# Transformer layers with gated branches, sparse attention and feed-forward, on one core

A Trainium2 kernel in raw Bass, and a series of changes to it. Each change is traced through the code, then its result is given.

The kernel streams weight tiles by DMA into the four slots of `raw`; ScalarE and VectorE split each tile into `whi` and `wlo`, and `three` multiplies the halves on TensorE in three products. Each of these three engines has a `Line` that counts its own increments, so a mark is a semaphore with a value and `wait` compares against it; `used`, `free`, `hi` and `lo` count tiles and PSUM banks in the same manner. In `block2`, `Attention.run` goes through 16 steps of (i, j, ab); a step uses banks `M[2 * ab]` and `M[2 * ab + 1]`, so neighbouring steps alternate between two bank pairs and two sets of buffers. Scores, maxima, exponentials, weights, turn and values of a step are chained by the marks in `scored`, `exped`, `scaled`, `turned`, `copied`, `out` and `freed`. Independent matrix products wait as closures in `p.fillers`, and `fill` emits them between the steps.

## The inputs

The reference program's inputs, by name, type and shape:

~~~text
x: float32 [1, 256, 1024]
c: float32 [1, 1024]
ctx: float32 [1, 256, 1024]
c_ctx: float32 [1024]
ada_w: float32 [2, 1024, 3072]
ada_b: float32 [2, 3072]
norm_pre: float32 [2, 1024]
norm_post: float32 [2, 1024]
w_in: float32 [2, 1024, 8704]
da_lambda: float32 [2, 4, 64]
da_subln: float32 [2, 128]
hy_short_w: float32 [2, 3, 1536]
hy_short_b: float32 [2, 1536]
hy_f_w1: float32 [2, 33, 64]
hy_f_b1: float32 [2, 64]
hy_f_w2: float32 [2, 64, 64]
hy_f_b2: float32 [2, 64]
hy_f_w3: float32 [2, 64, 1024]
hy_f_freq: float32 [2, 2, 64]
hy_bias: float32 [2, 512]
gm_ln_g: float32 [2, 512]
gm_ln_b: float32 [2, 512]
gm_ws: float32 [2, 8, 128, 128]
gm_bs: float32 [2, 8, 128]
w_branch: float32 [2, 3, 512, 1024]
w_out: float32 [2, 1024, 1024]
p_2: float32 [1, 1, 256, 256]
positions_2: int32 [1, 256]
g_mix_2: float32 [1, 1024]
w_in_2: float32 [1, 1024, 4888]
nsa_q_gain_2: float32 [1, 64]
nsa_kc_gain_2: float32 [1, 64]
nsa_ks_gain_2: float32 [1, 64]
nsa_kw_gain_2: float32 [1, 64]
nsa_pe_k_2: float32 [1, 32, 64]
nsa_pe_v_2: float32 [1, 32, 64]
nsa_ck_w1_2: float32 [1, 2048, 256]
nsa_ck_w2_2: float32 [1, 256, 64]
nsa_cv_w1_2: float32 [1, 2048, 256]
nsa_cv_w2_2: float32 [1, 256, 64]
moba_q_gain_2: float32 [1, 64]
moba_k_gain_2: float32 [1, 64]
w_up_nsa_2: float32 [1, 512, 1024]
w_up_moba_2: float32 [1, 512, 1024]
w_out_2: float32 [1, 1024, 1024]
g_ffn_2: float32 [1, 1024]
w_ffn_in_2: float32 [1, 1024, 5632]
w_ffn_out_2: float32 [1, 2816, 1024]
g_ple_2: float32 [1, 1024]
w_ple_gate_2: float32 [1, 1024, 1024]
w_ple_proj_2: float32 [1, 256, 1024]
~~~

## The kernel

This version passes the check below. Parts that the changes do not touch are left out, as marked.

~~~python
import math
from contextlib import ExitStack, contextmanager
import numpy as np
import concourse.bass as bass
from concourse import mybir
F32 = mybir.dt.float32
F32R = mybir.dt.float32r
I32 = mybir.dt.int32
ACT = mybir.ActivationFunctionType
ALU = mybir.AluOpType
AXX = mybir.AxisListType.X
P = 128
D = 1024
KT = D // P
TOK = 256
ALL = 2 * TOK
BR = 512
BT = BR // P
HEADS = 4
DEPTH = 2
EPS = 1e-6
RAW = 4
SPLIT = 4
AHEAD = 2
D_FF = 2816
FT = D_FF // P
NCMP = 15
NEG = -1e30
TWO_PI = 2.0 * math.pi
MAGIC = 1.5 * 2.0 ** 23
LAYER_TILES = 24 + 4 + 4 + 4 + 12 + 4 + 4 + 12 + 36 + 8
TILES = DEPTH * LAYER_TILES + 8 + 8 + 4 + 4 + 4 + 4 + 24 + 8 + 2 * FT + FT + 8 + 2
# ... lines 33 to 41 left out
    def __init__(self, sem):
        self.sem, self.off, self.sym = sem, 0, None
    def value(self, k=0):
        v = self.off + k
        return v if self.sym is None else self.sym + v
class Line:
    def __init__(self, eng, sem):
        self.eng, self.count = eng, Count(sem)
    def mark(self, ins):
        ins.then_inc(self.count.sem, 1)
        self.count.off += 1
        return (self.count, self.count.value())
    def wait(self, *marks):
        for m in marks:
            if m is not None:
                self.eng.wait_ge(m[0].sem, m[1])
    def last(self):
        return (self.count, self.count.value())
    def settle(self):
        self.eng.wait_ge(self.count.sem, self.count.value())
class SquareSum:
    def __init__(self, p, n, tiles=KT):
        self.p, self.n, self.tiles, self.k = p, n, tiles, 0
        self.late, self.read = None, [None, None]
# ... lines 66 to 72 left out
    def flush(self):
        if self.late:
            p, (k, a) = self.p, self.late
            p.pe.wait(a)
            self.read[k % 2] = p.pe.mark(p.nc.tensor.matmul(p.M[0][:, 0:self.n], p.mean_all, p.tmp[:, k % 2, 0:self.n], start=(k == 0), stop=(k == self.tiles - 1)))
            self.late = None
    def finish(self):
        self.flush()
        p = self.p
        return p.rsqrt(p.tmp[:, 2, 0:self.n], p.M[0][:, 0:self.n], self.read[(self.tiles - 1) % 2])
class Program:
    def __init__(self, nc, ctx, ins, out):
# ... lines 85 to 87 left out
        self.pe = Line(nc.tensor, self.sem("pe"))
        self.hi = Count(self.sem("tile_hi"))
        self.lo = Count(self.sem("tile_lo"))
        self.used = Count(self.sem("tile_used"))
        self.free = Count(self.sem("bank_free"))
        self.arrived = [self.sem(f"tile_arrived{r}") for r in range(RAW)]
        self.split_at = 0
        self.sym_tile = None
        self.loads = {}
        self.fillers = []
        self.ready = None
        self.G = [ctx.enter_context(nc.psum_tensor(f"gemm_bank{i}", [P, 512], F32)) for i in range(4)]
        self.M = [ctx.enter_context(nc.psum_tensor(f"misc_bank{i}", [P, 512], F32)) for i in range(4)]
        sb = self.sb
        self.raw = sb("raw", [P, RAW, 1024])
        self.whi = sb("whi", [P, SPLIT, 1024], F32R)
        self.wlo = sb("wlo", [P, SPLIT, 1024], F32R)
        self.x = sb("x", [P, KT, ALL])
        self.hhi = sb("hhi", [P, KT, ALL], F32R)
        self.hlo = sb("hlo", [P, KT, ALL], F32R)
        at = nc.sbuf_base
        self.arena = sb("arena", [P, 24, ALL])
        self.arena_r = nc.alloc_sbuf_tensor_at("arena_r", [P, 24, ALL], F32R, offset=at)
        at = nc.sbuf_base
        self.y = sb("y", [P, 12, ALL])
        self.y_r = nc.alloc_sbuf_tensor_at("y_r", [P, 12, ALL], F32R, offset=at)
        self.tmp = sb("tmp", [P, 5, ALL])
        self.kre, self.kim = self.y[:, 8:10, :], self.y[:, 10:12, :]
        self.wt = self.y[:, 4:6, :].rearrange("p a (b q) -> p (a b) q", q=TOK)
        self.stat = sb("stat", [P, 40])
        self.hy_rs = sb("hy_rs", [P, BT])
    def sem(self, name):
        return self.ctx.enter_context(self.nc.semaphore(name))
    def sb(self, name, shape, dt=F32):
        return self.ctx.enter_context(self.nc.sbuf_tensor(name, shape, dt))
    def load(self, name, dst=None, src=None, dt=F32, eng=None):
        src = self.ins[name] if src is None else src
        if dst is None:
            dst = self.sb(name + "_sb", list(src.shape), dt)[:]
        s = self.sem("in_" + name)
# ... lines 128 to 130 left out
    def need(self, line, *names):
        for n in names:
            line.eng.wait_ge(self.loads[n][1], 16)
    @contextmanager
    def roll(self, n, **step):
        counts = {"act": self.act.count, "dve": self.dve.count, "pe": self.pe.count, "tile": self.used, "bank": self.free}
        start = {k: c.off for k, c in counts.items()}
        hi0, split0 = self.hi.off, self.split_at
        assert step["tile"] % SPLIT == 0 and step.get("bank", 0) % 4 == 0
        eng = (mybir.EngineType.PE, mybir.EngineType.Activation, mybir.EngineType.DVE)
        with self.nc.Fori(0, n, 1, engines=eng) as i:
            for k, c in counts.items():
                c.sym = i * step.get(k, 0) if step.get(k, 0) else None
            self.sym_tile = i * step["tile"]
            self.turns = n
            yield i
        for k, c in counts.items():
            assert c.off == start[k] + step.get(k, 0), (k, c.off - start[k], step.get(k, 0))
            c.off = start[k] + n * step.get(k, 0)
            c.sym = None
        self.split_at = split0 + n * step["tile"]
        self.sym_tile = None
    def plus(self, v):
        return v if self.sym_tile is None else self.sym_tile + v
    def fill(self, n=1):
        while n and self.fillers:
            self.fillers.pop(0)()
            n -= 1
    def stream(self):
        sp, w, s_lo = self.nc.sync, self.ins["stream"], self.lo.sem
        for r in range(RAW):
            sp.dma_start(self.raw[:, r, :], w[r]).then_inc(self.arrived[r], 16)
        turns, rest = divmod(TILES - RAW, RAW)
        with sp.Fori(0, turns, 1) as i:
            for r in range(RAW):
                sp.wait_ge(s_lo, i * RAW + (r + 1))
                sp.dma_start(self.raw[:, r, :], w[i * RAW + (RAW + r)]).then_inc(self.arrived[r], 16)
        for r in range(rest):
            sp.wait_ge(s_lo, turns * RAW + r + 1)
            sp.dma_start(self.raw[:, r, :], w[turns * RAW + RAW + r]).then_inc(self.arrived[r], 16)
    def split(self):
        if self.sym_tile is None and self.split_at >= TILES:
            return
        t, act, dve = self.split_at, self.nc.scalar, self.nc.vector
        self.split_at += 1
        r, s = t % RAW, t % SPLIT
        turn = self.plus(t - r) if self.sym_tile is not None else t - r
        act.wait_ge(self.arrived[r], turn * (16 // RAW) + 16)
        if t >= SPLIT:
            act.wait_ge(self.used.sem, self.plus(t - SPLIT + 1))
        act.activation(self.whi[:, s, :], self.raw[:, r, :], ACT.Copy).then_inc(self.hi.sem, 1)
        dve.wait_ge(self.hi.sem, self.plus(t + 1))
        dve.tensor_tensor(self.wlo[:, s, :], self.raw[:, r, :], self.whi[:, s, :].bitcast(F32), ALU.subtract).then_inc(self.lo.sem, 1)
    def tile(self, products):
        self.split()
        t = self.used.off
        self.nc.tensor.wait_ge(self.lo.sem, self.plus(t + 1))
        s = t % SPLIT
        last = products(self.whi[:, s, :], self.wlo[:, s, :])
        last.then_inc(self.used.sem, 1)
        self.used.off += 1
        return (self.used, self.used.value())
    def bank(self):
        e = self.free.off
        if e >= 4:
            self.nc.tensor.wait_ge(self.free.sem, self.free.value(-3))
        return self.G[e % 4]
    def release(self, ins):
        ins.then_inc(self.free.sem, 1)
        self.free.off += 1
        return (self.free, self.free.value())
    def three(self, out, w_hi, w_lo, r_hi, r_lo, first, last):
        mm = self.nc.tensor.matmul
        mm(out, w_lo, r_hi, start=first, stop=False)
        mm(out, w_hi, r_lo, start=False, stop=False)
        return mm(out, w_hi, r_hi, start=False, stop=last)
    def feature_tile(self, n, rhs=None, col=0, nk=KT, bank=None):
        r_hi, r_lo = rhs or (self.hhi, self.hlo)
        def products(hi, lo):
            for k in range(nk):
                if self.ready:
                    self.pe.wait(self.ready[k])
                c = slice(col + k * P, col + (k + 1) * P)
                m = self.three(bank[:, 0:n], hi[:, c], lo[:, c], r_hi[:, k, 0:n], r_lo[:, k, 0:n], k == 0, k == nk - 1)
# ... lines 215 to 217 left out
    def token_gemm(self, ntt, evacuate, width=512):
        banks = []
        def one(g):
            def run():
                if g == 0:
                    for j in range(ntt):
                        self.nc.tensor.wait_ge(self.free.sem, self.free.value(j - 3))
                        banks.append(self.G[(self.free.off + j) % 4])
                def products(hi, lo):
                    for kk in range(2):
                        k = 2 * g + kk
                        c = slice(kk * 512, kk * 512 + width)
                        for j in range(ntt):
                            tk = slice(j * P, (j + 1) * P)
                            m = self.three(banks[j][:, 0:width], self.hhi[:, k, tk], self.hlo[:, k, tk], hi[:, c], lo[:, c], k == 0, k == KT - 1)
                    return m
                u = self.tile(products)
                if g == 3:
                    self.act.wait(u)
                    for j in range(ntt):
                        self.release(evacuate(j, banks[j]))
            return run
        return [one(g) for g in range(4)]
    def feature_gemm(self, tiles, n, evacuate):
        def one(j):
            def run():
                b = self.bank()
                u = self.tile(self.feature_tile(n, bank=b))
                self.release(evacuate(j, b, u))
            return run
        return [one(j) for j in range(tiles)]
    def halves(self, hi, lo, src, scale=1.0, waits=()):
        self.act.wait(*waits)
        a = self.act.mark(self.nc.scalar.activation(hi, src, ACT.Copy, scale=scale))
        self.dve.wait(a)
        return self.dve.mark(self.nc.vector.scalar_tensor_tensor(lo, src, scale, hi.bitcast(F32), ALU.mult, ALU.subtract))
# ... lines 254 to 264 left out
        def go(ins):
            dve.mark(ins)
            dve.settle()
# ... lines 268 to 317 left out
    def modulation_gemm(self, l, rows):
        nc, act, pe, dve = self.nc, self.act, self.pe, self.dve
        banks = []
        def one(c, k):
            def run():
                if k == 0:
                    if c == 0:
                        pe.wait(self.cond_mark)
                    banks.clear()
                    for j in range(2):
                        if self.free.off + j >= 4:
                            nc.tensor.wait_ge(self.free.sem, self.free.value(j - 3))
                        banks.append(self.G[(self.free.off + j) % 4])
                def products(hi, lo):
                    for j in range(2):
                        m = self.three(banks[j][0:2, :], self.chi[:, k, :], self.clo[:, k, :], hi[:, j * 512:(j + 1) * 512], lo[:, j * 512:(j + 1) * 512], k == 0, k == KT - 1)
                    return m
                u = self.tile(products)
                if k == KT - 1:
                    act.wait(u)
                    if c:
                        act.wait(self.turned)
                    for j in range(2):
                        done = self.release(nc.scalar.activation(rows[:, j, :], banks[j][0:2, :], ACT.Copy))
                    b = self.bank()
                    pe.wait(done)
                    for m in range(8):
                        t = nc.tensor.transpose(b[:, 2 * m:2 * m + 2], rows[:, m // 4, (m % 4) * P:(m % 4 + 1) * P], self.ident[0:2, 0:2])
                    self.turned = pe.mark(t)
                    dve.wait(self.turned)
                    self.release(nc.vector.tensor_copy(self.mods[l][:, 8 * c:8 * c + 8, :], b[:, 0:16].rearrange("p (m s) -> p m s", s=2)))
            return run
# ... lines 350 to 356 left out
        def bc(name, n):
            return self.loads[name][0].unsqueeze(2).broadcast_to([P, n, 2])
# ... lines 359 to 363 left out
    def make_h(self, n, scaled, shift, r_mark):
# ... lines 365 to 370 left out
        for k in range(KT + 1):
            if k < KT:
                t = self.tmp[:, slots[k % 4], 0:n]
                if k >= 4:
                    dve.wait(ready[k - 4])
                scaled(k, t)
                marks[k] = dve.last()
# ... lines 378 to 402 left out
        def scaled(k, t):
            for s in range(2):
                c = slice(s * TOK, (s + 1) * TOK)
                self.dve.mark(v.scalar_tensor_tensor(t[:, c], self.x[:, k, c], self.A[:, k, s:s + 1], self.tmp[:, 2, c], ALU.mult, ALU.mult))
        return self.make_h(ALL, scaled, lambda k, s: self.mod[:, k, s:s + 1], m)
    def lam(self, l):
# ... lines 409 to 424 left out
        return e[:, 3:4]
    def rope(self, ap, n, cos, sin, perm, mark, bank, tmp):
        nc, v, dve = self.nc, self.nc.vector, self.dve
        self.pe.wait(mark)
        p = self.pe.mark(nc.tensor.matmul(bank[:, 0:n], perm, ap, start=True, stop=True))
        dve.wait(p)
        dve.mark(v.tensor_tensor(tmp[:, 0:n], bank[:, 0:n], sin, ALU.mult))
        dve.mark(v.tensor_tensor(ap, ap, cos, ALU.mult))
        dve.settle()
        return dve.mark(v.tensor_tensor(ap, ap, tmp[:, 0:n], ALU.add))
    def diff_attention(self, l, parts, Kt, Qt, V, neg_lam, marks):
        nc, v, dve, act, pe = self.nc, self.nc.vector, self.dve, self.act, self.pe
        st = self.stat
        S = (self.M[0], self.M[1])
# ... lines 439 to 443 left out
        def scores(u):
            (q_off, k_off, nkeys), h, i = units[u]
            q = slice(q_off + i * P, q_off + (i + 1) * P)
            pe.wait(exp_done[0])
            for m in range(2):
                r = slice(m * 64, (m + 1) * 64)
                p = pe.mark(nc.tensor.matmul(S[m][:, 0:nkeys], Qt[r, h, q], Kt[r, h, k_off:k_off + nkeys], start=True, stop=True))
            return p
        def softmax(u, s_mark):
# ... lines 453 to 459 left out
            for m in range(2):
                exp_done[0] = act.mark(nc.scalar.activation(self.tmp[:, m, 0:nkeys], S[m][:, 0:nkeys], ACT.Exp, bias=st[:, c + 2 + m:c + 3 + m], scale=0.125, accum_out=st[:, c + 4 + m:c + 5 + m]))
        def weights(u):
            nkeys = units[u][0][2]
            c = 10 * (u % 2)
            dve.wait(exp_done[0])
            dve.mark(v.reciprocal(st[:, c + 6:c + 8], st[:, c + 4:c + 6]))
            dve.settle()
            dve.mark(v.tensor_tensor(st[:, c + 7:c + 8], st[:, c + 7:c + 8], neg_lam, ALU.mult))
            dve.mark(v.tensor_scalar(self.tmp[:, 0, 0:nkeys], self.tmp[:, 0, 0:nkeys], st[:, c + 6:c + 7], None, ALU.mult))
            dve.settle()
            dve.wait(w_read[0])
            return dve.mark(v.scalar_tensor_tensor(self.tmp[:, 2, 0:nkeys], self.tmp[:, 1, 0:nkeys], st[:, c + 7:c + 8], self.tmp[:, 0, 0:nkeys], ALU.mult, ALU.add))
        def turn(u, w_mark):
            nkt = units[u][0][2] // P
            pe.wait(w_mark, *wt_copied[-1:])
            for kt in range(nkt):
                p = nc.tensor.transpose(self.M[2][:, kt * P:(kt + 1) * P], self.tmp[:, 2, kt * P:(kt + 1) * P], self.ident)
            w_read[0] = pe.mark(p)
            act.wait(w_read[0], pv_done[0])
            i = units[u][2]
            wt_copied.append(act.mark(nc.scalar.activation(
                self.wt[:, 0:nkt, i * P:(i + 1) * P], self.M[2][:, 0:nkt * P].rearrange("p (k q) -> p k q", k=nkt), ACT.Copy)))
        def values(u):
            (q_off, k_off, nkeys), h, i = units[u]
            if i == 0:
                return
            nkt = nkeys // P
            pe.wait(wt_copied[-1], out_done[0])
            for kt in range(nkt):
                p = nc.tensor.matmul(self.M[3][:, 0:TOK], V[:, k_off // P + kt, h * P:(h + 1) * P], self.wt[:, kt, :], start=(kt == 0), stop=(kt == nkt - 1))
            pv_done[0] = pe.mark(p)
            act.wait(pv_done[0])
            out_done[0] = act.mark(nc.scalar.activation(self.y[:, h, q_off:q_off + TOK], self.M[3][:, 0:TOK], ACT.Copy))
# ... lines 494 to 661 left out
    def gmlp(self, l, ntt, marks):
# ... lines 663 to 686 left out
        for t in range(ntt):
            for j in range(BT):
                b = self.M[j]
                pe.wait(freed[j])
                p = pe.mark(nc.tensor.matmul(b[:, 0:2 * P], vt[:, t, j * P:(j + 1) * P], ws[:, 2 * j:2 * j + 2, :], start=True, stop=True))
                dve.wait(p)
# ... lines 693 to 701 left out
    def merge(self, branches, n, gated):
# ... lines 703 to 705 left out
        with self.roll(branches, tile=12, bank=8, act=8, dve=8) as i:
            rhs = gated(i)
            for pair in range(4):
                def terms(hi, lo):
                    for o in range(2):
                        nc.tensor.wait_ge(self.free.sem, self.free.value(o - 3))
# ... lines 712 to 716 left out
                self.tile(terms)
                for o in range(2):
                    e = self.free.off % 4
                    sel = self.M[e]
                    u = self.tile(self.feature_tile(n, bank=sel))
# ... lines 722 to 745 left out
def gate_tile(p, n, slot, yt, j):
    nc, v, dve, act = p.nc, p.nc.vector, p.dve, p.act
    b = p.bank()
    u = p.tile(p.feature_tile(n, bank=b))
# ... lines 750 to 780 left out
def block1_layer(p, l, x_mark, sums):
# ... lines 782 to 787 left out
    K, Q, V = p.arena[:, 12:16, :], p.arena[:, 16:20, :], p.arena[:, 20:24, :]
    def copy_to(dst, width):
        def evacuate(j, b, u):
            act.wait(u)
            return nc.scalar.activation(dst[:, j, 0:width], b[:, 0:width], ACT.Copy)
        return evacuate
# ... lines 794 to 812 left out
    for j in range(8):
        T = (K, Q)[j // 4]
# ... lines 815 to 824 left out
    def gelu_to(j, b, u):
        act.wait(u)
        return nc.scalar.activation(gu[:, j, 0:n], b[:, 0:n], ACT.Gelu)
# ... lines 828 to 851 left out
    def gated(i):
        return (lambda k: arenaR[:, i * 8 + k, 0:n]), (lambda k: arenaR[:, i * 8 + (4 + k), 0:n])
    return gated, n
def block1_out(p, n, m_mark):
# ... lines 856 to 861 left out
    for o in range(KT):
        b = p.bank()
        u = p.tile(p.feature_tile(n, bank=b))
# ... lines 865 to 880 left out
def second_norm(p, gain, sums):
    v = p.nc.vector
    p.need(p.dve, gain)
    g = p.loads[gain][0]
    m = sums.finish()
    return p.make_h(TOK, lambda k, t: p.dve.mark(v.scalar_tensor_tensor(t, p.x[:, k, 0:TOK], g[:, k:k + 1], p.tmp[:, 2, 0:TOK], ALU.mult, ALU.mult)), None, m)
class Compress:
    def __init__(self, p, z, which, X, xh, xl):
        self.p, self.z, self.which, self.X, self.xh, self.xl = p, z, which, X, xh, xl
# ... lines 890 to 907 left out
    def products(self):
        p = self.p
        b = p.bank()
        p.pe.wait(self.ready)
        for g in range(4):
            def products(hi, lo):
                for q in range(4):
                    jj, c = 4 * g + q, slice(q * 256, (q + 1) * 256)
                    r = p.three(b[0:2 * NCMP, 0:256], self.xh[:, jj, :], self.xl[:, jj, :], hi[:, c], lo[:, c], jj == 0, jj == 15)
                return r
            u = p.tile(products)
# ... lines 919 to 925 left out
        self.silu = p.dve.mark(p.nc.vector.scalar_tensor_tensor(self.rows, self.rows, 1.0, linear, ALU.add, ALU.mult))
    def turn(self, hid):
        p = self.p
        b = p.bank()
        p.pe.wait(self.silu)
        for o in range(2):
            t = p.nc.tensor.transpose(b[:, o * 2 * NCMP:(o + 1) * 2 * NCMP], self.rows[:, o * P:(o + 1) * P], p.ident[0:2 * NCMP, 0:2 * NCMP])
        self.turned = p.pe.mark(t)
        p.act.wait(self.turned)
        return p.release(p.nc.scalar.activation(hid, b[:, 0:4 * NCMP].rearrange("p (o n) -> p o n", o=2), ACT.Copy, scale=0.5))
class HeadTiles:
    SLOTS = [0, 1, 2, 3, 6, 7] + list(range(8, 16))
    def __init__(self, p, Z, cos, sin):
        self.p, self.Z, self.cos, self.sin = p, Z, cos, sin
        self.late, self.n, self.read = None, 0, [None, None]
# ... lines 941 to 943 left out
    def tile(self):
        p, n = self.p, self.n
        act, L = p.nc.scalar, p.loads
        b = p.bank()
        u = p.tile(p.feature_tile(TOK, bank=b))
        z = self.Z[:, self.SLOTS[n], :]
        p.act.wait(u, self.read[n % 2])
        a = p.act.mark(act.activation(z, b[:, 0:TOK], ACT.Identity, bias=p.zero, scale=L["head_gain"][0][:, n:n + 1]))
        r = p.release(act.activation(self.sq[:, n % 2, :], b[:, 0:TOK], ACT.Square))
        self.flush()
        self.late = (n, z, a, r)
        self.n += 1
    def flush(self):
        if not self.late:
            return
        p, (n, z, a, r) = self.p, self.late
        nc, v, L = p.nc, p.nc.vector, p.loads
        self.late = None
        turned = p.M[2 + n % 2]
        p.pe.wait(a, r, self.done.get(n - 2))
        self.read[n % 2] = p.pe.mark(nc.tensor.matmul(p.M[0][0:32, 0:TOK], L["head_sum"][0][:, n, :], self.sq[:, n % 2, :], start=(n == 0), stop=(n == 13)))
        q = p.pe.mark(nc.tensor.matmul(turned[:, 0:TOK], L["perm2"][0], z, start=True, stop=True))
        p.dve.wait(q)
        p.dve.mark(v.tensor_tensor(self.rot[:, n % 2, :], turned[:, 0:TOK], self.sin, ALU.mult))
        p.dve.mark(v.tensor_tensor(z, z, self.cos, ALU.mult))
        p.dve.settle()
        self.done[n] = p.dve.mark(v.tensor_tensor(z, z, self.rot[:, n % 2, :], ALU.add))
    def spread(self, hr):
        p = self.p
        for m, n in enumerate((4, 5, 10, 11, 12, 13)):
            z = self.Z[:, self.SLOTS[n], :]
            s = p.M[2 + m % 2]
            p.pe.wait(self.done[n - 2] if m < 2 else self.done[("k", m - 2)])
            q = p.pe.mark(p.nc.tensor.matmul(s[:, 0:TOK], p.loads["head_spread"][0][:, n, :], hr, start=True, stop=True))
            p.dve.wait(q)
            p.dve.settle()
            self.done[("k", m)] = p.dve.mark(p.nc.vector.tensor_tensor(z, z, s[:, 0:TOK], ALU.mult))
            p.fill()
class Attention:
    def __init__(self, p, Z, kcT, vc, VM, VS, factor, gates, cmp_add, YN, YM, ident_r, tri_r):
        self.p, self.Z, self.kcT, self.vc, self.VM, self.VS = p, Z, kcT, vc, VM, VS
        self.factor, self.gates, self.cmp_add, self.YN, self.YM = factor, gates, cmp_add, YN, YM
        self.ident_r, self.tri_r = ident_r, tri_r
        self.steps = [(i, j, ab) for i in range(2) for j in range(4) for ab in range(2)]
# ... lines 988 to 990 left out
        self.PT = [a[:, 15 + ab, :].rearrange("p (b k q) -> p b k q", b=2, k=2) for ab in range(2)]
        self.PT2 = a[:, 17, :].rearrange("p (b k q) -> p b k q", b=2, k=2)
        self.PTc = p.y[0:NCMP, 11, 0:2 * P].rearrange("p (b q) -> p b q", b=2)
        self.Ec = p.y[:, 11, 2 * P:2 * P + 32].rearrange("p (b n) -> p b n", b=2)
        self.diag = [p.x[:, 0:3, TOK + ab * P:TOK + ab * P + P] for ab in range(2)]
        self.stat = [p.stat[:, 12 * ab:12 * ab + 12] for ab in range(2)]
        self.scored, self.exped, self.scaled, self.turned, self.copied, self.out, self.freed = ({} for _ in range(7))
    def scores(self, s):
        i, j, ab = self.steps[s]
        p, mm = self.p, self.p.nc.tensor.matmul
        A, B = p.M[2 * ab], p.M[2 * ab + 1]
        nk = P * (i + 1)
        r, q_, own = slice(ab * 64, ab * 64 + 64), slice(i * P, (i + 1) * P), slice(i * P, nk)
        p.pe.wait(self.freed.get(s - 2))
        for kind, (qt, kt) in enumerate(((j, 6), (j, 7), (8 + j, 12 + j))):
            bank, c = (A, kind * nk) if kind < 2 else (B, 0)
            mm(bank[:, c:c + nk], self.Z[r, qt, q_], self.Z[r, kt, 0:nk], start=True, stop=False)
            mm(bank[:, c + i * P:c + nk], self.ident_r, self.tri_r, start=False, stop=True)
        mm(B[:, TOK:TOK + NCMP], self.Z[r, j, q_], self.kcT[r, 0, 0:NCMP], start=True, stop=False)
        self.scored[s] = p.pe.mark(mm(B[:, TOK:TOK + NCMP], p.ident, self.cmp_add[:, i, :], start=False, stop=True))
    def maxima(self, s):
        i, j, ab = self.steps[s]
        p, v, dve = self.p, self.p.nc.vector, self.p.dve
        A, B, st, nk = p.M[2 * ab], p.M[2 * ab + 1], self.stat[ab], P * (i + 1)
        dve.wait(self.scored[s])
        dve.settle()
        dve.mark(v.tensor_reduce(st[:, 0:2], A[:, 0:2 * nk].rearrange("p (b n) -> p b n", b=2), AXX, ALU.max, negate=True))
        dve.mark(v.tensor_reduce(st[:, 2:3], B[:, 0:nk], AXX, ALU.max, negate=True))
        dve.mark(v.tensor_reduce(st[:, 3:4], B[:, TOK:TOK + NCMP], AXX, ALU.max, negate=True))
        dve.settle()
        self.scored[s] = dve.mark(v.tensor_tensor(st[:, 0:4], st[:, 0:4], self.factor[:, i, j, ab, :], ALU.mult))
    def exponentials(self, s):
        i, j, ab = self.steps[s]
        p, act = self.p, self.p.act
        A, B, st, nk = p.M[2 * ab], p.M[2 * ab + 1], self.stat[ab], P * (i + 1)
        act.wait(self.scored[s], self.turned.get(s - 2))
        for c, (dst, src) in enumerate(((self.E[ab][:, 0, 0:nk], A[:, 0:nk]), (self.E[ab][:, 1, 0:nk], A[:, nk:2 * nk]),
                                        (self.E2[:, ab, 0:nk], B[:, 0:nk]), (self.Ec[:, ab, 0:NCMP], B[:, TOK:TOK + NCMP]))):
            self.exped[s] = act.mark(p.nc.scalar.activation(dst, src, ACT.Exp, bias=st[:, c:c + 1], scale=self.factor[:, i, j, ab, c:c + 1], accum_out=st[:, 4 + c:5 + c]))
    def weights(self, s):
        i, j, ab = self.steps[s]
        p, v, dve, st = self.p, self.p.nc.vector, self.p.dve, self.stat[ab]
        dve.wait(self.exped[s])
        dve.mark(v.tensor_scalar(st[:, 4:8], st[:, 4:8], 1e-30, None, ALU.max))
        dve.settle()
        dve.mark(v.reciprocal(st[:, 8:12], st[:, 4:8]))
        dve.settle()
        dve.mark(v.tensor_tensor(st[:, 8:12], st[:, 8:12], self.gates[:, i, j, ab, :], ALU.mult))
        dve.settle()
        dve.mark(v.tensor_tensor(self.diag[ab], p.ident.unsqueeze(1).broadcast_to([P, 3, P]), st[:, 8:11].unsqueeze(2).broadcast_to([P, 3, P]), ALU.mult))
        self.scaled[s] = dve.mark(v.tensor_scalar(self.Ec[:, ab, 0:NCMP], self.Ec[:, ab, 0:NCMP], st[:, 11:12], None, ALU.mult))
    def turn(self, s):
        i, j, ab = self.steps[s]
        p, mm = self.p, self.p.nc.tensor.matmul
        A, B = p.M[2 * ab], p.M[2 * ab + 1]
        p.pe.wait(self.scaled[s])
        for kind, (bank, src) in enumerate(((A, self.E[ab][:, 0, :]), (A, self.E[ab][:, 1, :]), (B, self.E2[:, ab, :]))):
            for kt in range(i + 1):
                c = (kind % 2) * TOK + kt * P
                mm(bank[:, c:c + P], src[:, kt * P:(kt + 1) * P], self.diag[ab][:, kind, :], start=True, stop=True)
        self.turned[s] = p.pe.mark(p.nc.tensor.transpose(B[0:NCMP, TOK:TOK + P], self.Ec[:, ab, 0:NCMP], p.ident))
        p.act.wait(self.turned[s], self.out.get(s - 2))
        act = p.nc.scalar.activation
        n = i + 1
        p.act.mark(act(self.PT[ab][:, :, 0:n, :], A[:, :].rearrange("p (b k q) -> p b k q", b=2, k=2)[:, :, 0:n, :], ACT.Copy))
        p.act.mark(act(self.PT2[:, ab, 0:n, :], B[:, 0:TOK].rearrange("p (k q) -> p k q", k=2)[:, 0:n, :], ACT.Copy))
        self.copied[s] = p.act.mark(act(self.PTc[:, ab, :], B[0:NCMP, TOK:TOK + P], ACT.Copy))
    def values(self, s):
        i, j, ab = self.steps[s]
        p, mm = self.p, self.p.nc.tensor.matmul
        A, B, o, q_ = p.M[2 * ab], p.M[2 * ab + 1], slice(ab * 64, ab * 64 + 64), slice(i * P, (i + 1) * P)
        hd = (2 * j + ab) * 64
        p.pe.wait(self.copied[s])
        mm(A[o, 0:P], self.vc[0:NCMP, o], self.PTc[:, ab, :], start=True, stop=False)
        for kind in range(2):
            for kt in range(i + 1):
                mm(A[o, 0:P], self.VS[:, kt, kind * P + ab * 64:kind * P + ab * 64 + 64], self.PT[ab][:, kind, kt, :], start=False, stop=(kind == 1 and kt == i))
        for kt in range(i + 1):
            m = mm(B[o, 0:P], self.VM[:, kt, hd:hd + 64], self.PT2[:, ab, kt, :], start=(kt == 0), stop=(kt == i))
        self.out[s] = p.pe.mark(m)
        p.dve.wait(self.out[s])
        p.dve.mark(p.nc.vector.tensor_copy(self.YN[o, j, q_], A[o, 0:P]))
        self.freed[s] = p.dve.mark(p.nc.vector.tensor_copy(self.YM[o, j, q_], B[o, 0:P]))
    def run(self):
        n = len(self.steps)
        for s in range(n + 1):
            if s < n:
                self.scores(s)
            if s:
                self.weights(s - 1)
            if s < n:
                self.maxima(s)
                self.exponentials(s)
            if s:
                self.turn(s - 1)
                self.p.fill()
                self.values(s - 1)
def block2(p, x_mark, sums):
    nc, v, dve, act, pe = p.nc, p.nc.vector, p.dve, p.act, p.pe
    pool = nc.gpsimd
    pool.wait_ge(x_mark[0].sem, x_mark[1])
    p.load("head_spread", p.shared[0:32, 0:1792].rearrange("p (a n) -> p a n", a=14), eng=pool)
# ... lines 1093 to 1095 left out
    L = {k: m[0] for k, m in p.loads.items()}
    p.need(act, "head_gain", "causal")
    p.need(dve, "head_gain", "cmp_any")
    p.need(pe, "perm2", "head_sum", "head_spread", "block_mean", "ck_w2", "cv_w2", "cmp_add")
    cos, sin, trig_mark = p.trig
    dve.wait(x_mark, trig_mark)
    act.wait(x_mark)
    h = second_norm(p, "g_mix", sums)
    ident_r, tri_r = p.y_r[:, 9, 0:P], p.y_r[:, 9, P:2 * P]
    act.mark(nc.scalar.activation(ident_r, p.ident, ACT.Copy))
    act.mark(nc.scalar.activation(tri_r, L["causal"], ACT.Copy))
    Z = p.arena[:, 0:8, :].rearrange("p a (b t) -> p (a b) t", t=TOK)
    for z in (4, 5):
        b = p.bank()
        u = p.tile(p.feature_tile(TOK, bank=b))
# ... lines 1111 to 1113 left out
    X = p.y[:, 10, 0:32 * NCMP].rearrange("p (a n) -> p a n", a=16)
# ... lines 1115 to 1120 left out
    for _ in range(3):
        heads.tile()
    ck.products()
    cv.prepare(ck.used)
    for _ in range(2):
        heads.tile()
    m = ck.turn(hid)
    heads.tile()
# ... lines 1129 to 1139 left out
    for _ in range(2):
        heads.tile()
# ... lines 1142 to 1144 left out
    heads.tile()
# ... lines 1146 to 1153 left out
    for _ in range(5):
        heads.tile()
    heads.flush()
    VM, VS = p.arena[:, 8:10, :], p.arena[:, 10:12, :]
    gate = p.sb("gate2", [P, 2, 24])[:]
    def values_gates(j, b):
        act.mark(nc.scalar.activation(VS[:, j, 0:256], b[:, 0:256], ACT.Copy))
        return nc.scalar.activation(gate[:, j, :], b[:, 256:280], ACT.Tanh, scale=0.5)
    p.fillers += p.token_gemm(2, lambda j, b: nc.scalar.activation(VM[:, j, :], b[:, :], ACT.Copy))
    p.fillers += p.token_gemm(2, values_gates, 280)
    sel = [p.arena[:, 18 + n // 2, (n % 2) * TOK:(n % 2) * TOK + TOK] for n in range(12)] + [p.y[:, n, TOK:ALL] for n in range(4, 8)]
    def branch_gate(n, b, u):
        act.wait(u)
        return nc.scalar.activation(sel[n], b[:, 0:TOK], ACT.Tanh, scale=0.5)
    p.fillers += p.feature_gemm(16, TOK, branch_gate)
    hr = p.tmp[0:32, 4, 0:TOK]
    act.wait(heads.read[1], kc_sum)
    act.mark(nc.scalar.activation(hr, p.M[0][0:32, 0:TOK], ACT.Sqrt, bias=p.eps[0:32, :]))
    a = act.mark(nc.scalar.activation(kc_r, b[:, 0:NCMP], ACT.Sqrt, bias=p.eps))
    dve.wait(a)
    m = dve.mark(v.reciprocal(hr, hr))
    dve.mark(v.reciprocal(kc_r, kc_r))
    dve.settle()
    kc_done = dve.mark(v.scalar_tensor_tensor(kc, kc, L["head_gain"][:, 14:15], kc_r, ALU.mult, ALU.mult))
    p.fill(2)
    pe.wait(m, vc_mark)
    for i in range(2):
        t = pe.mark(nc.tensor.transpose(b[:, 2 * P + 32 * i:2 * P + 32 * i + 32], hr[:, i * P:(i + 1) * P], p.ident[0:32, 0:32]))
    factor = p.x[:, 3, TOK:TOK + 64].rearrange("p (i j a c) -> p i j a c", i=2, j=4, a=2)
    gates = p.x[:, 3, TOK + 64:TOK + 128].rearrange("p (i j a c) -> p i j a c", i=2, j=4, a=2)
    dve.wait(t)
    for i in range(2):
        for c, row in ((0, 0), (1, 0), (2, 12), (3, 0)):
            rows = b[:, 2 * P + 32 * i + row:2 * P + 32 * i + row + 8].rearrange("p (j a) -> p j a", a=2)
            f = dve.mark(v.tensor_scalar(factor[:, i, :, :, c], rows, 0.125, None, ALU.mult))
    pe.wait(f)
    p.rope(kc, NCMP, cos[:, 31::16], sin[:, 31::16], L["perm2"], kc_done, b, p.tmp[:, 3, :])
    p.fill(2)
    heads.spread(hr)
    g_mark = (p.free, p.free.value())
    dve.wait(g_mark)
    dve.mark(v.tensor_scalar(gate, gate, 1.0, 0.5, ALU.add, ALU.mult))
    dve.mark(v.memset(gates[:, :, :, :, 2], 1.0))
    dve.settle()
    by_head = gate.rearrange("p i (a j k) -> p i j a k", a=2, j=4)
    for i in range(2):
        for c, k in ((0, 1), (1, 2)):
            dve.mark(v.tensor_copy(gates[:, i, :, :, c], by_head[:, i, :, :, k]))
        dve.mark(v.tensor_scalar(gates[:, i, :, :, 3], by_head[:, i, :, :, 0], L["cmp_any"][:, i:i + 1], None, ALU.mult))
    qk = dve.last()
    pe.wait(qk)
    act.wait(qk)
    YN = p.y[:, 0:2, :].rearrange("p a (b t) -> p (a b) t", t=TOK)
    YM = p.y[:, 2:4, :].rearrange("p a (b t) -> p (a b) t", t=TOK)
    att = Attention(p, Z, kcT, vc, VM, VS, factor, gates, L["cmp_add"], YN, YM, ident_r, tri_r)
    att.run()
    assert not p.fillers
    last = att.freed[15]
    act.wait(last)
    dve.settle()
    R = p.arena_r
    both = []
    for br, Y in enumerate((YN, YM)):
        both.append([p.halves(R[:, br * 8 + k, 0:TOK], R[:, br * 8 + 4 + k, 0:TOK], Y[:, k, :]) for k in range(BT)])
    dve.wait((p.free, p.free.value()))
    acc = p.arena[:, 0:8, TOK:ALL]
    ready = []
    for pair in range(4):
        for br in range(2):
            banks = [p.bank()]
            p.nc.tensor.wait_ge(p.free.sem, p.free.value(-2))
            banks.append(p.G[(p.free.off + 1) % 4])
            def terms(hi, lo):
                for o in range(2):
                    for k in range(BT):
                        if pair == 0:
                            pe.wait(both[br][k])
                        c = slice((o * BT + k) * P, (o * BT + k + 1) * P)
                        m = p.three(banks[o][:, 0:TOK], hi[:, c], lo[:, c], R[:, br * 8 + k, 0:TOK], R[:, br * 8 + 4 + k, 0:TOK], k == 0, k == BT - 1)
                return m
            u = p.tile(terms)
            dve.wait(u)
            for o in range(2):
                n = 2 * pair + o
                dst = p.tmp[:, o, 0:TOK] if br else acc[:, n, :]
                p.release(v.scalar_tensor_tensor(dst, sel[br * 8 + n], 1.0, banks[o][:, 0:TOK], ALU.add, ALU.mult))
        dve.wait((p.free, p.free.value()))
        for o in range(2):
            n = 2 * pair + o
            d = dve.mark(v.tensor_tensor(acc[:, n, :], acc[:, n, :], p.tmp[:, o, 0:TOK], ALU.add))
            dve.settle()
            ready.append(p.halves(p.hhi[:, n, 0:TOK], p.hlo[:, n, 0:TOK], acc[:, n, :], 0.5, (d,)))
    p.ready = ready
    sums = SquareSum(p, TOK)
    for o in range(KT):
        b = p.bank()
        u = p.tile(p.feature_tile(TOK, bank=b))
# ... lines 1251 to 1255 left out
    def ffn_pair(f):
        e = p.free.off % 4
        up, gt = p.bank(), p.M[e]
        ug = p.tile(p.feature_tile(TOK, bank=gt))
        uu = p.tile(p.feature_tile(TOK, bank=up))
# ... lines 1261 to 1282 left out
    def down(k, first, final):
        def products(hi, lo):
            for o in range(KT):
                c = slice(o * P, (o + 1) * P)
                m = p.three(out_banks[o][:, 0:TOK], hi[:, c], lo[:, c], ah[:, k, :], al[:, k, :], first, final)
            return m
        return p.tile(products)
# ... lines 1290 to 1309 left out
    for o in range(KT):
        b = p.bank()
        u = p.tile(p.feature_tile(TOK, bank=b))
# ... lines 1313 to 1317 left out
    for g in range(2):
        def products(hi, lo):
            for o in range(4):
                for k in range(2):
# ... lines 1322 to 1325 left out
        u = p.tile(products)
# ... lines 1327 to 1337 left out
SMALL = ["norm_pre0", "norm_post0", "ada_b0", "norm_pre1", "norm_post1", "ada_b1", "lambda",
# ... lines 1339 to 1380 left out
def _columns(w):
    k, n = w.shape
    return w.reshape(k // P, P, n // P, P).transpose(2, 1, 0, 3).reshape(n // P, P, k)
def _rows(w):
    return w.reshape(4, 2, P, 512).transpose(0, 2, 1, 3).reshape(4, P, 1024)
def _feat(a):
    t, f = a.shape
    return a.T.reshape(f // P, P, t).transpose(1, 0, 2)
def _vec(a):
    return a.reshape(-1, P).T
def _layout(i):
# ... lines 1392 to 1398 left out
    def ada(l):
        tiles.append(i["ada_w"][l].reshape(KT, P, 3, 1024).transpose(2, 0, 1, 3).reshape(24, P, 1024))
# ... lines 1401 to 1462 left out
    a["head_gain"] = np.stack([np.tile(i[n][0], 2) for n in gains], axis=1)
# ... lines 1464 to 1470 left out
    a["rope"] = np.stack([np.cos(ang), np.sin(ang)], axis=1).astype(f)
    def rotation(half, width, rotated):
        m = np.zeros((P, P), f)
        for x in range(P):
# ... lines 1475 to 1479 left out
        return m
    a["perm1"], a["perm2"] = rotation(16, 32, 64), rotation(8, 16, 16)
    inv2 = (f(500000.0) ** (-np.arange(8, dtype=f) / f(8))).astype(f)
    a["inv_freq"] = np.where(d % 64 < 16, inv2[d % 8], f(0.0)).astype(f)[:, None]
    lt = np.linspace(0.0, 1.0, TOK, dtype=f)[:, None]
    wpos = (f(2.0 * math.pi / TOK) * np.arange(TOK, dtype=f))[:, None]
    bands = np.linspace(1e-4, 15, 16, dtype=f)[None, :]
    bw = (bands * wpos).astype(np.float64)
    a["hy_z"] = np.concatenate([lt, np.cos(bw), -np.sin(bw)], axis=1).astype(f).T
    deltas = np.abs(np.linspace(math.log(1e-2) / 1.5, math.log(1e-2) / 0.3, BR, dtype=f))
    a["hy_decay"] = np.exp((-lt * deltas).astype(np.float64)).astype(f).reshape(2, P, BR).transpose(1, 0, 2)
    w = 2.0 * math.pi * (np.arange(TOK) + 0.5) / 512.0
    c, s = np.cos(w[None, :] * t[:, None]), -np.sin(w[None, :] * t[:, None])
    a["dft"] = np.concatenate([c, s], axis=1).astype(f).reshape(2, P, 512).transpose(1, 0, 2)
    a["idft"] = (np.concatenate([c.T, s.T], axis=0) / TOK).astype(f).reshape(4, P, TOK).transpose(1, 0, 2)
    q, k = np.arange(P)[:, None], np.arange(P)[None, :]
    a["causal"] = np.where(k <= q, 0.0, NEG).astype(f)
    end = np.arange(NCMP) * 16 + 31
    keep = (end[None, None, :] <= (np.arange(P)[:, None, None] + P * np.arange(2)[None, :, None]))
    a["cmp_any"], a["cmp_add"] = keep[:, :, 0].astype(f), np.where(keep | ~keep[:, :, 0:1], 0.0, NEG).astype(f)
    hs = np.zeros((P, 14, 32), f)
    sp = np.zeros((32, 14, P), f)
    for n in range(14):
        for half in range(2):
            hs[half * 64:half * 64 + 64, n, 2 * n + half] = 1.0 / 64
            sp[2 * n + half, n, half * 64:half * 64 + 64] = 1.0
    a["head_sum"], a["head_spread"] = hs, sp
    a["block_mean"] = np.kron(np.eye(2, dtype=f), np.full((64, 64), 1.0 / 64, f))
    return {n: np.ascontiguousarray(x) for n, x in a.items()}
def kernel(**inputs):
# ... lines 1510 to 1513 left out
    ins = {n: nc.dram_tensor(f"in_{n}", x.shape, mybir.dt.from_np(x.dtype), kind="ExternalInput").ap() for n, x in arrays.items()}
    out = nc.dram_tensor("out", (P, KT, TOK), F32, kind="ExternalOutput").ap()
# ... lines 1516 to 1520 left out
~~~

## The check

Each version is built for the chip and then run in the instruction-level simulator with its race detector on. The run must end, and the outputs must be finite and agree with the reference within bounds. A version can fail by a data race (a PSUM bank conflict among them), a semaphore race, a deadlock, NaN or inf, wrong values, a read of memory that it has not written, or a refusal by the build. The simulator fills memory that was never written with NaN and refuses most reads of bytes that still belong to an earlier tile.

## Change 1, to the kernel above

~~~diff
--- before.py
+++ after.py
@@ -968,9 +968,10 @@
         p.dve.mark(v.tensor_tensor(z, z, self.cos, ALU.mult))
         p.dve.settle()
         self.done[n] = p.dve.mark(v.tensor_tensor(z, z, self.rot[:, n % 2, :], ALU.add))
-    def spread(self, hr):
+    def spread(self, hr, start, stop):
         p = self.p
-        for m, n in enumerate((4, 5, 10, 11, 12, 13)):
+        for m in range(start, stop):
+            n = (4, 5, 10, 11, 12, 13)[m]
             z = self.Z[:, self.SLOTS[n], :]
             s = p.M[2 + m % 2]
             p.pe.wait(self.done[n - 2] if m < 2 else self.done[("k", m - 2)])
@@ -994,6 +995,7 @@
         self.Ec = p.y[:, 11, 2 * P:2 * P + 32].rearrange("p (b n) -> p b n", b=2)
         self.diag = [p.x[:, 0:3, TOK + ab * P:TOK + ab * P + P] for ab in range(2)]
         self.stat = [p.stat[:, 12 * ab:12 * ab + 12] for ab in range(2)]
+        self.ready = {}
         self.scored, self.exped, self.scaled, self.turned, self.copied, self.out, self.freed = ({} for _ in range(7))
     def scores(self, s):
         i, j, ab = self.steps[s]
@@ -1071,6 +1073,12 @@
         p.dve.wait(self.out[s])
         p.dve.mark(p.nc.vector.tensor_copy(self.YN[o, j, q_], A[o, 0:P]))
         self.freed[s] = p.dve.mark(p.nc.vector.tensor_copy(self.YM[o, j, q_], B[o, 0:P]))
+        if i and ab:
+            p.dve.settle()
+            self.ready[j] = [p.halves(self.half(p.hhi, br, j), self.half(p.hlo, br, j), Y[:, j, :], 1.0, (self.freed[s],)) for br, Y in enumerate((self.YN, self.YM))]
+    @staticmethod
+    def half(h, br, k):
+        return h[:, br * BT + k, TOK:ALL]
     def run(self):
         n = len(self.steps)
         for s in range(n + 1):
@@ -1175,10 +1183,13 @@
     dve.mark(v.reciprocal(kc_r, kc_r))
     dve.settle()
     kc_done = dve.mark(v.scalar_tensor_tensor(kc, kc, L["head_gain"][:, 14:15], kc_r, ALU.mult, ALU.mult))
-    p.fill(2)
+    p.fill()
     pe.wait(m, vc_mark)
+    heads.spread(hr, 0, 3)
+    p.rope(kc, NCMP, cos[:, 31::16], sin[:, 31::16], L["perm2"], kc_done, p.M[0], p.tmp[:, 3, :])
     for i in range(2):
         t = pe.mark(nc.tensor.transpose(b[:, 2 * P + 32 * i:2 * P + 32 * i + 32], hr[:, i * P:(i + 1) * P], p.ident[0:32, 0:32]))
+    p.fill()
     factor = p.x[:, 3, TOK:TOK + 64].rearrange("p (i j a c) -> p i j a c", i=2, j=4, a=2)
     gates = p.x[:, 3, TOK + 64:TOK + 128].rearrange("p (i j a c) -> p i j a c", i=2, j=4, a=2)
     dve.wait(t)
@@ -1186,10 +1197,7 @@
         for c, row in ((0, 0), (1, 0), (2, 12), (3, 0)):
             rows = b[:, 2 * P + 32 * i + row:2 * P + 32 * i + row + 8].rearrange("p (j a) -> p j a", a=2)
             f = dve.mark(v.tensor_scalar(factor[:, i, :, :, c], rows, 0.125, None, ALU.mult))
-    pe.wait(f)
-    p.rope(kc, NCMP, cos[:, 31::16], sin[:, 31::16], L["perm2"], kc_done, b, p.tmp[:, 3, :])
-    p.fill(2)
-    heads.spread(hr)
+    heads.spread(hr, 3, 6)
     g_mark = (p.free, p.free.value())
     dve.wait(g_mark)
     dve.mark(v.tensor_scalar(gate, gate, 1.0, 0.5, ALU.add, ALU.mult))
@@ -1212,9 +1220,6 @@
     act.wait(last)
     dve.settle()
     R = p.arena_r
-    both = []
-    for br, Y in enumerate((YN, YM)):
-        both.append([p.halves(R[:, br * 8 + k, 0:TOK], R[:, br * 8 + 4 + k, 0:TOK], Y[:, k, :]) for k in range(BT)])
     dve.wait((p.free, p.free.value()))
     acc = p.arena[:, 0:8, TOK:ALL]
     ready = []
@@ -1227,9 +1232,9 @@
                 for o in range(2):
                     for k in range(BT):
                         if pair == 0:
-                            pe.wait(both[br][k])
+                            pe.wait(att.ready[k][br])
                         c = slice((o * BT + k) * P, (o * BT + k + 1) * P)
-                        m = p.three(banks[o][:, 0:TOK], hi[:, c], lo[:, c], R[:, br * 8 + k, 0:TOK], R[:, br * 8 + 4 + k, 0:TOK], k == 0, k == BT - 1)
+                        m = p.three(banks[o][:, 0:TOK], hi[:, c], lo[:, c], att.half(p.hhi, br, k), att.half(p.hlo, br, k), k == 0, k == BT - 1)
                 return m
             u = p.tile(terms)
             dve.wait(u)
~~~

The change splits `spread` into two ranges around a `rope` that now uses `p.M[0]`, redistributes `p.fill` calls, and moves the `YN`/`YM` `halves` into `values`, writing columns `TOK:ALL` of `hhi`/`hlo`. Two things are to be checked: whether every filler that writes `gate` is issued before `g_mark` is taken, and whether columns `TOK:ALL` of `hhi` and `hlo` hold nothing still to be read when `values` writes them.

`token_gemm` returns four closures, so its two calls append eight, and `feature_gemm(16, TOK, branch_gate)` puts sixteen behind them. `values_gates` writes `gate` in the eighth closure. `fill` pops from the front, and ahead of `g_mark` stand one `p.fill()`, three pops in `spread(hr, 0, 3)`, one `p.fill()` and three pops in `spread(hr, 3, 6)`: eight. The eighth closure's two `release` calls are inside `p.free.value()`, so `dve.wait(g_mark)` covers both `gate` writes. `run` pops sixteen times for the remaining sixteen.

The fillers read `r_hi[:, k, 0:n]` with n 256, or `tk` slices of tokens 0 to 255, so they stay out of columns 256 to 511. Older matmuls on those columns were issued on PE before `values`. `halves` waits for `self.freed[s]`, which follows `p.dve.wait(self.out[s])`, a PE mark; the Trainium skill, "TensorE: Matmul & The Clock Gate", says matmuls complete in program order. All those reads are over before ScalarE writes `hhi` and VectorE, behind it, writes `hlo`. At `i and ab` all four pieces of `Y[:, j, :]` exist. The `rope` into `p.M[0]` stands behind `pe.wait(m, vc_mark)`, whose `m` follows the ScalarE read of that bank into `hr`, and `pe.wait(qk)` puts `scores(0)` behind its VectorE read.

Verdict: it passes the check.

Result: the version passed the check.

## Change 2, on top of change 1

~~~diff
--- before.py
+++ after.py
@@ -92,6 +92,7 @@
         self.free = Count(self.sem("bank_free"))
         self.arrived = [self.sem(f"tile_arrived{r}") for r in range(RAW)]
         self.split_at = 0
+        self.early = 0
         self.sym_tile = None
         self.loads = {}
         self.fillers = []
@@ -135,7 +136,7 @@
     def roll(self, n, **step):
         counts = {"act": self.act.count, "dve": self.dve.count, "pe": self.pe.count, "tile": self.used, "bank": self.free}
         start = {k: c.off for k, c in counts.items()}
-        hi0, split0 = self.hi.off, self.split_at
+        split0, early = self.split_at, self.early
         assert step["tile"] % SPLIT == 0 and step.get("bank", 0) % 4 == 0
         eng = (mybir.EngineType.PE, mybir.EngineType.Activation, mybir.EngineType.DVE)
         with self.nc.Fori(0, n, 1, engines=eng) as i:
@@ -148,6 +149,7 @@
             assert c.off == start[k] + step.get(k, 0), (k, c.off - start[k], step.get(k, 0))
             c.off = start[k] + n * step.get(k, 0)
             c.sym = None
+        assert self.early == early
         self.split_at = split0 + n * step["tile"]
         self.sym_tile = None
     def plus(self, v):
@@ -168,21 +170,31 @@
         for r in range(rest):
             sp.wait_ge(s_lo, turns * RAW + r + 1)
             sp.dma_start(self.raw[:, r, :], w[turns * RAW + RAW + r]).then_inc(self.arrived[r], 16)
-    def split(self):
-        if self.sym_tile is None and self.split_at >= TILES:
+    def split_hi(self):
+        t, act = self.split_at, self.nc.scalar
+        if self.sym_tile is None and t >= TILES:
             return
-        t, act, dve = self.split_at, self.nc.scalar, self.nc.vector
-        self.split_at += 1
         r, s = t % RAW, t % SPLIT
-        turn = self.plus(t - r) if self.sym_tile is not None else t - r
-        act.wait_ge(self.arrived[r], turn * (16 // RAW) + 16)
+        act.wait_ge(self.arrived[r], self.plus(t - r) * (16 // RAW) + 16)
         if t >= SPLIT:
             act.wait_ge(self.used.sem, self.plus(t - SPLIT + 1))
         act.activation(self.whi[:, s, :], self.raw[:, r, :], ACT.Copy).then_inc(self.hi.sem, 1)
+    def split_lo(self):
+        t, dve = self.split_at, self.nc.vector
+        if self.sym_tile is None and t >= TILES:
+            return
+        r, s = t % RAW, t % SPLIT
         dve.wait_ge(self.hi.sem, self.plus(t + 1))
         dve.tensor_tensor(self.wlo[:, s, :], self.raw[:, r, :], self.whi[:, s, :].bitcast(F32), ALU.subtract).then_inc(self.lo.sem, 1)
+        self.split_at += 1
+        self.early += 1
+    def split(self):
+        self.split_hi()
+        self.split_lo()
     def tile(self, products):
-        self.split()
+        if self.early <= AHEAD:
+            self.split()
+        self.early -= 1
         t = self.used.off
         self.nc.tensor.wait_ge(self.lo.sem, self.plus(t + 1))
         s = t % SPLIT
@@ -1082,16 +1094,17 @@
     def run(self):
         n = len(self.steps)
         for s in range(n + 1):
+            if s:
+                self.turn(s - 1)
             if s < n:
                 self.scores(s)
+                self.p.split_hi()
+                self.maxima(s)
+                self.p.split_lo()
+                self.exponentials(s)
+                self.weights(s)
+            self.p.fill()
             if s:
-                self.weights(s - 1)
-            if s < n:
-                self.maxima(s)
-                self.exponentials(s)
-            if s:
-                self.turn(s - 1)
-                self.p.fill()
                 self.values(s - 1)
 def block2(p, x_mark, sums):
     nc, v, dve, act, pe = p.nc, p.nc.vector, p.dve, p.act, p.pe
@@ -1220,6 +1233,9 @@
     act.wait(last)
     dve.settle()
     R = p.arena_r
+    both = []
+    for br, Y in enumerate((YN, YM)):
+        both.append([p.halves(R[:, br * 8 + k, 0:TOK], R[:, br * 8 + 4 + k, 0:TOK], Y[:, k, :]) for k in range(BT)])
     dve.wait((p.free, p.free.value()))
     acc = p.arena[:, 0:8, TOK:ALL]
     ready = []
@@ -1232,9 +1248,9 @@
                 for o in range(2):
                     for k in range(BT):
                         if pair == 0:
-                            pe.wait(att.ready[k][br])
+                            pe.wait(both[br][k])
                         c = slice((o * BT + k) * P, (o * BT + k + 1) * P)
-                        m = p.three(banks[o][:, 0:TOK], hi[:, c], lo[:, c], att.half(p.hhi, br, k), att.half(p.hlo, br, k), k == 0, k == BT - 1)
+                        m = p.three(banks[o][:, 0:TOK], hi[:, c], lo[:, c], R[:, br * 8 + k, 0:TOK], R[:, br * 8 + 4 + k, 0:TOK], k == 0, k == BT - 1)
                 return m
             u = p.tile(terms)
             dve.wait(u)
~~~

The change divides `split` into `split_hi` and `split_lo`, lets tiles be split ahead under `early`, reorders `run`, and feeds `terms` from `both` in `arena_r` again. Two things are to be checked: whether `early`, `split_at` and `used` keep each `whi`/`wlo` slot intact until its tile is consumed, and whether `weights(s)` overwrites `diag[ab]` and `Ec` only after `turn(s-2)` has read them.

`split_lo` raises `split_at` and `early` together; `tile` raises `used.off` and lowers `early`; `roll` advances both tile counts by `n * step["tile"]` and asserts `early` unchanged. So `early` equals `split_at` minus `used.off`. A `tile` entered at 2 splits to 3 and leaves 2. In `run` the pair `split_hi`, `split_lo` goes from 2 to 3, and the filler's `tile` sees 3 above `AHEAD`, skips its split and leaves 2; sixteen fillers remain for the sixteen steps. The split of tile t therefore has t equal to `used.off` + 2 and waits for `used` at t - 3, which is `used.off` - 1 and already issued. That is the last read of tile t - 4 in the same slot. The `wlo` write waits for `hi` at t + 1 behind it. Each slot stays intact.

`exponentials(s)` waits on `self.turned.get(s - 2)` before ScalarE rewrites `Ec`. `weights(s)` waits on `exped[s]`, counted by that same ScalarE code. `turned[s - 2]` marks the transpose, the last PE reader, and matmuls complete in program order, so `diag[ab]` and `Ec` are free. Each attention wait in the new order is for an increment emitted ahead of it, so no cycle closes.

Verdict: it passes the check.

Result: the version passed the check.

## Change 3, to the kernel above

~~~diff
--- before.py
+++ after.py
@@ -1496,7 +1496,7 @@
     a["causal"] = np.where(k <= q, 0.0, NEG).astype(f)
     end = np.arange(NCMP) * 16 + 31
     keep = (end[None, None, :] <= (np.arange(P)[:, None, None] + P * np.arange(2)[None, :, None]))
-    a["cmp_any"], a["cmp_add"] = keep[:, :, 0].astype(f), np.where(keep | ~keep[:, :, 0:1], 0.0, NEG).astype(f)
+    a["cmp_any"], a["cmp_add"] = keep[:, :, 0].astype(f), np.where(keep, 0.0, NEG).astype(f)
     hs = np.zeros((P, 14, 32), f)
     sp = np.zeros((32, 14, P), f)
     for n in range(14):
~~~

The change builds `cmp_add` from `keep` alone, so that a query row with no permitted compressed key gets `NEG` in every column instead of zeros. Two things are to be checked: whether in such rows the scaled score plus the bias from `st` gives `ACT.Exp` an argument with a finite result, and whether the zero from `cmp_any` in `gates` turns those rows of `Ec` into finite zeros.

`end[0]` is 31, so `keep[:, 0, 0]` is false for queries 0 to 30, and those 31 rows of `cmp_add` hold `NEG` in all 15 columns. `scores` adds it in PSUM; an fp32 ulp at 1e30 is 2^76, so the score vanishes and all 15 entries equal -1e30. `maxima` sets `st[:, 3:4]` to 1e30 times the factor f, rounded. The Trainium skill, "ScalarE: Activation LUTs", applies scale and bias as one multiply-add with a single rounding. The argument of `ACT.Exp` is then the rounding error of the bias. With 24-bit mantissas and f of exponent e, a nonzero error is at least 2^(53+e), above 10^14 for f near 0.1. Its sign follows each row's f: a negative error gives 0, a positive one gives inf across the 15 columns read from `B[:, TOK:TOK + NCMP]`.

`weights` multiplies `Ec` by `st[:, 11:12]`, where `cmp_any` has put a zero gate. Rows of 0 stay 0, their sum being clamped at 1e-30. Rows of inf times 0 become NaN, so the gate does not remove what the exponential made.

Verdict: it produces NaN or inf.

Result: the version produced NaN or inf.

~~~text
NonfiniteError: dt.float32@misc_bank1_set+256:[[512, 128], [1, 15]]_acted has 210 nonfinite elements, 10.9375%
~~~

## Change 4, to the kernel above

~~~diff
--- before.py
+++ after.py
@@ -1053,14 +1053,15 @@
         act = p.nc.scalar.activation
         n = i + 1
         p.act.mark(act(self.PT[ab][:, :, 0:n, :], A[:, :].rearrange("p (b k q) -> p b k q", b=2, k=2)[:, :, 0:n, :], ACT.Copy))
-        p.act.mark(act(self.PT2[:, ab, 0:n, :], B[:, 0:TOK].rearrange("p (k q) -> p k q", k=2)[:, 0:n, :], ACT.Copy))
-        self.copied[s] = p.act.mark(act(self.PTc[:, ab, :], B[0:NCMP, TOK:TOK + P], ACT.Copy))
+        a = p.act.mark(act(self.PT2[:, ab, 0:n, :], B[:, 0:TOK].rearrange("p (k q) -> p k q", k=2)[:, 0:n, :], ACT.Copy))
+        d = p.dve.mark(p.nc.vector.tensor_copy(self.PTc[:, ab, :], B[0:NCMP, TOK:TOK + P]))
+        self.copied[s] = (a, d)
     def values(self, s):
         i, j, ab = self.steps[s]
         p, mm = self.p, self.p.nc.tensor.matmul
         A, B, o, q_ = p.M[2 * ab], p.M[2 * ab + 1], slice(ab * 64, ab * 64 + 64), slice(i * P, (i + 1) * P)
         hd = (2 * j + ab) * 64
-        p.pe.wait(self.copied[s])
+        p.pe.wait(*self.copied[s])
         mm(A[o, 0:P], self.vc[0:NCMP, o], self.PTc[:, ab, :], start=True, stop=False)
         for kind in range(2):
             for kt in range(i + 1):
~~~

The change moves the copy of the transposed block from `B` into `PTc` from ScalarE to VectorE and makes `copied[s]` a pair of marks. Two things are to be checked: whether the VectorE copy is ordered after the transpose that marks `turned[s]`, and whether `PTc[:, ab, :]` is overwritten only after the matmuls of `values(s-2)` have read it.

`run` issues for VectorE, in iteration s + 1, `weights(s)`, then `maxima(s + 1)`, then in `turn(s)` the new `tensor_copy` from `B[0:NCMP, TOK:TOK + P]`. The last PE mark VectorE waited for is `scored[s + 1]` in `maxima(s + 1)`. On PE the three kinds of matmul and the transpose that makes `turned[s]` come after that mark. `p.act.wait(self.turned[s], self.out.get(s - 2))` holds ScalarE alone. At s 0 VectorE can therefore read `M[1]`, partitions 0 to 14, while the transpose writes the same partitions of that bank. The Trainium skill, "PSUM — Partial Sum Buffer", forbids two engines in one bank and 32-partition quadrant at once, and the copy can also take bytes from before the transpose.

The ScalarE copy into `PT2` also reads that bank, unordered with the VectorE copy; it starts behind `turned[s]`, so the clash with the transpose is met first. `PTc[:, ab, :]` itself is safe: `p.dve.wait(self.out[s])` in `values(s - 2)` stands earlier on the VectorE queue. The missing order is the one after the transpose.

Verdict: it fails with a data race.

Result: the version failed with a data race.

~~~text
PsumBankConflict: PSUM bank conflict (core 0): DVE READ(misc_bank1) and the earlier PE WRITE(misc_bank1) both use PSUM bank 5, partitions 0-31, and nothing orders them: the earlier instruction is PE instruction #5658 and engine DVE is only synchronized with PE instructions through #5654. Two engines may not access one 2048-byte PSUM bank within the same 32-partition quadrant at the same time, reads included and whether or not their bytes overlap (here partitions 0-14 on PE and 0-14 on DVE): the bank is one single-ported RAM per partition and the hardware does not arbitrate. On trn2 the NEFF runs to completion and NRT reports TRAINIUM_NC_ERROR_TYPE_PSUM_COLLISION (NRT_EXEC_COMPLETED_WITH_ERR, code 1004), a colliding read can return corrupted data and a colliding Activation or DVE write is mostly dropped; measured for every pairing of a PE write, an Activation read or write and a DVE read or write in one block, clean across quadrants and across banks. Order the two with a semaphore wait, or put them on different banks. (neuron-cc's scheduler fences such pairs, in a pass concourse does not run; Tile serializes the accesses to each PSUM bank.)
[cut]
~~~

## Change 5, on top of change 1

~~~diff
--- before.py
+++ after.py
@@ -1082,16 +1082,16 @@
     def run(self):
         n = len(self.steps)
         for s in range(n + 1):
+            if s:
+                self.turn(s - 1)
             if s < n:
                 self.scores(s)
-            if s:
-                self.weights(s - 1)
-            if s < n:
                 self.maxima(s)
                 self.exponentials(s)
+            self.p.fill()
+            if s < n:
+                self.weights(s)
             if s:
-                self.turn(s - 1)
-                self.p.fill()
                 self.values(s - 1)
 def block2(p, x_mark, sums):
     nc, v, dve, act, pe = p.nc, p.nc.vector, p.dve, p.act, p.pe
@@ -1220,6 +1220,9 @@
     act.wait(last)
     dve.settle()
     R = p.arena_r
+    both = []
+    for br, Y in enumerate((YN, YM)):
+        both.append([p.halves(R[:, br * 8 + k, 0:TOK], R[:, br * 8 + 4 + k, 0:TOK], Y[:, k, :]) for k in range(BT)])
     dve.wait((p.free, p.free.value()))
     acc = p.arena[:, 0:8, TOK:ALL]
     ready = []
~~~

The change reorders `run` so that `turn(s-1)` precedes `scores(s)` and `weights(s)` follows the fill in the same iteration, and computes `both` into `arena_r` while `terms` keeps reading `att.ready`. Two things are to be checked: whether `weights(s)` rewrites `diag[ab]` and `Ec` only after `turn(s-2)` has read them, and whether the `both` writes touch only `arena_r` bytes whose attention readers have finished.

`turn(s - 2)` is now emitted at the head of iteration s - 1, and its transpose carries the mark `turned[s - 2]`. `scores(s)` is emitted in iteration s, so `scored[s]` is a later value of the same `pe` semaphore. `maxima(s)` makes VectorE wait for it, and `weights(s)` stands behind `maxima(s)` on VectorE. PE matmuls complete in program order, so the readers of `diag[ab]` have finished. ScalarE rewrites `Ec` first, in `exponentials(s)`, behind `self.turned.get(s - 2)`; `weights(s)` then waits for `exped[s]`. Both buffers are rewritten after their readers. Each attention wait in the new order is for an increment emitted ahead of it, so no cycle closes.

The `both` halves write rows `br * 8 + k` and `br * 8 + 4 + k`, rows 0 to 15, columns 0 to 255. There lie `Z` tiles, `VM`, `VS`, `E` and `E2`, and `PT[0]` at row 15, all read by PE matmuls up to `values(15)`. `out[15]` marks the last of them, `freed[15]` follows it on VectorE, and `act.wait(last)` precedes the first ScalarE write. VectorE writes each `lo` behind that. `sel` uses arena rows 18 to 23 and `acc` columns 256 to 511, so neither is touched.

Verdict: it passes the check.

Result: the version passed the check.

## Change 6, on top of change 5

~~~diff
--- before.py
+++ after.py
@@ -1220,9 +1220,6 @@
     act.wait(last)
     dve.settle()
     R = p.arena_r
-    both = []
-    for br, Y in enumerate((YN, YM)):
-        both.append([p.halves(R[:, br * 8 + k, 0:TOK], R[:, br * 8 + 4 + k, 0:TOK], Y[:, k, :]) for k in range(BT)])
     dve.wait((p.free, p.free.value()))
     acc = p.arena[:, 0:8, TOK:ALL]
     ready = []
~~~

The change deletes the loop that computes `both` into `arena_r` after attention and leaves the operands of `terms` as they were. Two things are to be checked: whether everything `terms` reads comes from `hhi` and `hlo` under `att.ready`, with no remaining use of `both`, and whether the writes to `acc` remain ordered after attention's last reads of those `arena` rows without the deleted instructions.

`terms` in the version it starts from reads `att.half(p.hhi, br, k)` and `att.half(p.hlo, br, k)` and waits with `pe.wait(att.ready[k][br])`. Those entries come from `values` at steps 9, 11, 13 and 15, one for each k, with the VectorE mark of the `lo` write, itself behind the ScalarE write of `hi`. The name `both` stood in the deleted loop and in none of these lines. The loop's marks advanced `act` and `dve`, but every later wait takes its value from the counter at emission, so the numbers shift together. All operands of `terms` are still produced and awaited.

`acc` is `p.arena[:, 0:8, TOK:ALL]`, the odd tiles of `Z`, such as 1, 3 and 7. PE reads them in `scores`, the last time at step 15. VectorE writes `acc`, and it has already passed `p.dve.wait(self.out[s])` for step 15 in `values`; that PE mark lies behind every attention matmul, and matmuls complete in program order. `act.wait(last)` and `dve.settle()` remain in place. The order never rested on the deleted writes.

Verdict: it passes the check.

Result: the version passed the check.

## Change 7, to the kernel above

~~~diff
--- before.py
+++ after.py
@@ -1074,16 +1074,16 @@
     def run(self):
         n = len(self.steps)
         for s in range(n + 1):
+            if s:
+                self.turn(s - 1)
             if s < n:
                 self.scores(s)
-            if s:
-                self.weights(s - 1)
-            if s < n:
                 self.maxima(s)
                 self.exponentials(s)
+            self.p.fill()
+            if s < n:
+                self.weights(s)
             if s:
-                self.turn(s - 1)
-                self.p.fill()
                 self.values(s - 1)
 def block2(p, x_mark, sums):
     nc, v, dve, act, pe = p.nc, p.nc.vector, p.dve, p.act, p.pe
~~~

The change reorders `run` so that `turn(s-1)` comes before `scores(s)`, while `weights(s)` runs in its own step after `p.fill()`, which is now called in every iteration. Two things are to be checked: whether `diag[ab]`, `Ec` and `stat[ab]` are rewritten for step `s` only after all readers of step `s-2` finish, and whether the new engine orders leave no cycle among the `pe`, `act` and `dve` waits.

`diag[ab]` and `Ec` are read on PE by `turn(s - 2)`, emitted in iteration s - 1 and closed by the mark `turned[s - 2]`. `exponentials(s)` waits on that mark before ScalarE rewrites `Ec`, and `weights(s)` waits on `exped[s]` before VectorE rewrites `diag[ab]`. In `stat[ab]`, columns 0 to 3 were read by `exponentials(s - 2)`, which VectorE awaited in `weights(s - 2)`. Columns 4 to 7 are rewritten by ScalarE behind `scored[s]`, which `maxima(s)` marks after `dve.settle()`, so `weights(s - 2)` has ended. Columns 8 to 11 belong to VectorE behind the same settle.

PE needs `scaled[s - 1]` for `turn(s - 1)` and `freed[s - 2]` for `scores(s)`, both emitted in iteration s - 1. ScalarE needs `turned[s - 1]` and `out[s - 3]` for its copies, then `scored[s]`. VectorE needs `scored[s]`, `exped[s]`, then `out[s - 1]`. A filler waits on its own split, `used` three tiles back and earlier releases. Every increment awaited among these three engines is emitted before its wait and each queue follows emission order, so no circle closes. Seventeen `fill` calls empty the fourteen closures left.

Verdict: it passes the check.

Result: the version passed the check.
